# A change to a kernel

A Trainium2 kernel in Tile. Each change is traced through the code before it is run; then its result is given, and at the end why.

## The inputs

From the reference program:

~~~python
D_MODEL = 1024
BATCH = 1
SEQ = 256
DEPTH = 1
CONV_CH = D_MODEL // 2
CONV_WIDTH = 31
DA_HEADS = 4
DA_HEAD_DIM = 64
DA_V_DIM = 2 * DA_HEAD_DIM
ATTN_W = DA_HEADS * DA_V_DIM
N_BRANCH = 2
COL_CONV = 2 * CONV_CH
COL_Q = DA_HEADS * 2 * DA_HEAD_DIM
COL_K = DA_HEADS * 2 * DA_HEAD_DIM
COL_V = ATTN_W
COL_GATE = N_BRANCH * D_MODEL
IN_COLS = COL_CONV + COL_Q + COL_K + COL_V + COL_GATE
N_GROUPS = 4
EXPERTS_PER_GROUP = 8
N_EXPERTS = N_GROUPS * EXPERTS_PER_GROUP
TOP_K_IN_GROUP = 2
D_EXPERT = D_MODEL // 2
Q_BLOCK = 128
ROW_BLOCK = 128
EPS = 1e-6
HEAD_DIM = 64
GROUP_WIDTH = D_MODEL // 4
MIX_WIDTH = 4 * GROUP_WIDTH
N_GROUP_HEADS = GROUP_WIDTH // HEAD_DIM
SHORT_CONV_K = 3
DSWA_CONFIGS = ((128, 1), (512, 4), (2048, 16))
POOL_WINDOWS = (2, 4, 8, 16)
POOL_GROUP = GROUP_WIDTH // len(POOL_WINDOWS)
ROPE_THETA = 500000.0
ROPE_DIM = HEAD_DIM // 4
MEM_LEN = 256
XA_HEADS = 4
XA_HEAD_DIM = D_MODEL // XA_HEADS
D_FF = ((8 * D_MODEL // 3 + 127) // 128) * 128
def setup_inputs(seed=0):
    out = dict(first_inputs(seed))
    for name, value in second_inputs(seed + 1).items():
        if name != "x":
            out[name + "_2"] = value
    return out
def setup_inputs(seed=0):
    import zlib
    import numpy as np
    out = dict(_drawn_inputs(seed))
    spreads = {}
    factors = {'conv_ln_b': 2.8,
     'lambda_q1': 3.451,
     'b_router_group': 3.178,
     'b_router_expert': 3.179,
     'g_mix_2': 3.519,
     'b_forget_2': 64.0,
     'pool_scale_2': 8.0,
     'g_xa_2': 8.0,
     'g_mem_2': 8.0,
     'g_ffn_2': 18.015}
    for name, (base, spread) in spreads.items():
        noise = np.random.default_rng([zlib.crc32(name.encode()), seed]).standard_normal(out[name].shape)
        drawn = base * np.exp(spread * noise) if base else spread * noise
        out[name] = __import__('jax').numpy.asarray(drawn.astype(out[name].dtype))
    for name, factor in factors.items():
        out[name] = (out[name] * factor).astype(out[name].dtype)
    return out
~~~

## The kernel

This version passes the check below. Parts that the changes do not touch are left out, as marked.

~~~python
import math
from contextlib import ExitStack
import numpy as np
import concourse.bass as bass
import concourse.tile as tile
from concourse import mybir
from concourse.bass import ds
F32 = mybir.dt.float32
F32R = mybir.dt.float32r
I32 = mybir.dt.int32
AF = mybir.ActivationFunctionType
OP = mybir.AluOpType
AX = mybir.AxisListType
PSUM = bass.MemoryType.PSUM
P = 128
T = 256
D = 1024
KT = D // P
EPS = 1e-6
NEG = -1e30
N_EXP = 32
CAP = 32
CH = 4096
FF = 2816
NFF = FF // P
SLOTS = 21
K1 = 5
K2 = 6
RING = (6, 12, 17, 20, 5, 7, 12, 9)
KV_PLACE = {36: 2, 52: 2}
AHEAD = 3
LAG = 5
TAPS = 3
HEAD_STEP = 2
LAST = 12
NATURAL = 1
ATT = (2, 1)
LNY = (1, 1, 1, 1, 1, 1, 1)
SQ_ACT = 0
QN_ACT = 0
AHEAD_OF_LAST = (1, 4)
MEM_AT = 12
FILL = 1
MOE_KV = 8
MOE_AT = 6
RANK = 4
V_PLACE = 3
MIX_PART = 3
XA_PART = 4
FULL = [('w1', 8), ('w1', 9), ('w1', 11), ('w1', 13), ('w1', 15), ('w1', 17), ('w1', 19)]
NACT = 0
ACT_EVERY = 2
KV_EARLY = sum(KV_PLACE.values()) + MOE_KV
LAM_INIT = 0.8 - 0.6 * math.exp(-0.3 * 0)
class Cols:
    def __init__(self, spec):
        self.at = {}
        n = 0
        for name, w in spec:
            self.at[name] = (n, w)
            n += w
        self.n = n
PAR = Cols(
# ... lines 64 to 70 left out
CON = Cols(
# ... lines 72 to 77 left out
    def put(name, a):
        o, w = CON.at[name]
        c[:, o : o + w] = a
# ... lines 81 to 105 left out
def blocks_T(w, cols=P):
    k, n = w.shape
    b = w.reshape(k // P, P, n // cols, cols).transpose(1, 2, 0, 3)
    return b.reshape(P, -1)
def blocks_N(w):
    return w.reshape(KT, P, 512).transpose(1, 0, 2).reshape(P, -1)
def chunks(*parts):
    a = np.concatenate(parts, 1)
    n = a.shape[1] // 2048
    return np.ascontiguousarray(a.reshape(P, n, 2048).transpose(1, 0, 2))
def pack(x):
    f = {k: np.asarray(v) for k, v in x.items()}
    par = np.zeros((P, PAR.n), np.float32)
    def put(name, a):
        o, w = PAR.at[name]
        par[:, o : o + w] = a
    def chan(v):
        return v.reshape(-1, P).T
# ... lines 124 to 129 left out
    put("q_g", np.tile(f["q_norm_g"][0], 2)[:, None])
    put("k_g", np.tile(f["k_norm_g"][0], 2)[:, None])
# ... lines 132 to 145 left out
    par[:8, o] = np.tile(f["b_forget_2"][0], 2)
# ... lines 147 to 192 left out
    def __init__(self, at):
        self.at = at
    def __getitem__(self, index):
        return self.at(index[1])[:, index[2]]
class Net:
    def __init__(self, ctx, tc, io, out, probe=None):
        self.ctx, self.tc, self.nc, self.io, self.out = ctx, tc, tc.nc, io, out
        self.probe = probe or (lambda *a: None)
        self.uid = 0
        self.threads = []
        self.blocks = []
        self.splits = []
        self.staged = []
        self.before_rest = lambda: None
        self.filler = lambda: None
        self.horizon = 0
    def nm(self, base):
        self.uid += 1
        return f"{base}_{self.uid}"
    def t(self, pool, shape, tag, dt=F32, bufs=None):
        kw = {} if bufs is None else {"bufs": bufs}
        return pool.tile(shape, dt, tag=tag, name=self.nm(tag), **kw)
    def bank(self):
        return self.t(self.ps, [P, 512], "ps")
    def k1(self, dt=F32):
        return self.t(self.scratch, [P, T], "k1", dt, K1)
    def k2(self, dt=F32):
        return self.t(self.scratch, [P, 2 * T], "k2", dt, K2)
    def spawn(self, gen, delay=0):
        th = [gen, delay]
        self.threads.append(th)
        return th
    def after(self, delay, *fns):
        def run():
            for f in fns:
                f()
            return
            yield
        return self.spawn(run(), delay)
    def tick(self):
        for th in list(self.threads):
            if th[1] > 0:
                th[1] -= 1
                continue
            try:
                n = next(th[0])
                th[1] = (n or 1) - 1
            except StopIteration:
                self.threads.remove(th)
    def finish(self, *ths):
        while any(th in self.threads for th in ths):
            for th in ths:
                if th in self.threads:
                    try:
                        next(th[0])
                    except StopIteration:
                        self.threads.remove(th)
    def slot(self, dt=F32):
        i = self.free_slots.pop(0)
        return i, self.t(self.slots, [P, 2048], f"slot{i}", dt, 1)
    def again(self, slot, dt):
        i = slot[0]
        return i, self.t(self.slots, [P, 2048], f"slot{i}", dt, 1)
    def release(self, *slots):
        for s in slots:
            self.free_slots.append(s[0])
        self.pump()
    def load_next(self):
        key, src = self.coming.pop(0)
        s = self.slot()
        if key == ("w1", 0):
            for c in (slice(0, 1024), slice(1024, 2048)):
                self.nc.sync.dma_start(s[1][:, c], src[:, c])
        else:
            self.nc.sync.dma_start(s[1][:], src)
        self.loaded[key] = s
    def pump(self, limit=None):
        if limit is not None:
            self.limit = limit
        while self.coming and len(self.loaded) < self.limit and self.free_slots:
            self.load_next()
    def take(self, key):
        while key not in self.loaded:
            assert self.coming and self.free_slots, (key, len(self.loaded))
            self.load_next()
        return self.loaded[key][1]
    def done(self, key):
        self.release(self.loaded.pop(key))
    def queue(self, name, shapes):
        n = len(shapes)
        return [
            ((name, j // 2), j % 2, s, j % 2 == 1 or j == n - 1, (name == "wkv" and j < KV_EARLY) or (name, j) in FULL) for j, s in enumerate(shapes)
        ]
# ... lines 286 to 297 left out
        def low():
            self.nc.vector.tensor_tensor(lo, w, hi.bitcast(F32), OP.subtract)
            done()
        self.staged.append((low, (r(hi), r(lo)), lambda: self.release(s)))
    def complete(self):
        low, parts, release = self.staged.pop(0)
        if low:
            low()
        self.splits.append((parts, release))
    def next_block(self):
        self.fill_splits()
        if not self.splits:
            if not self.staged:
                self.split_next()
            self.complete()
        return self.splits.pop(0)
    def fill_splits(self):
        for _ in range(len(self.staged)):
            self.complete()
        while len(self.splits) + len(self.staged) < AHEAD + 1 and self.horizon > 0 and self.free_slots:
            self.split_next()
    def par(self, name, j=0, w=1):
        o, _ = PAR.at[name]
        return self.params[:, o + j : o + j + w]
    def con(self, name, j=0, w=None):
        o, n = CON.at[name]
        return self.consts[:, o + j : o + (n if w is None else j + w)]
# ... lines 325 to 339 left out
    def stat(self, st, sq, first, last):
        for tt in range(2):
            self.nc.tensor.matmul(
                st[:, tt : tt + 1], sq[:, tt * P : tt * P + P], self.ones[:, :1],
                start=first and tt == 0, stop=last, skip_group_check=True,
            )
    def rstd(self, st, n, rn):
        v = self.t(self.sm, [P, 2], "var")
        self.nc.vector.tensor_scalar(v[:], st[:, :2], 1.0 / n, EPS, OP.mult, OP.add)
        y = self.rsqrt(v[:], 2)
        self.nc.vector.tensor_copy(rn[:], y[:])
        dg = self.k1()
        for tt in range(2):
            self.nc.vector.tensor_scalar(
                dg[:, tt * P : tt * P + P], self.ident[:], y[:, tt : tt + 1], None, OP.mult
            )
        return dg
    def spread(self, dg, rb):
        pb = self.bank()
        self.nc.tensor.matmul(pb[:, :T], self.ones[:], dg[:], start=True, stop=True)
        self.nc.scalar.activation(rb[:], pb[:, :T], AF.Copy)
    def hilo(self, hi, lo, src, scale=None):
        nc = self.nc
        if scale is None:
            nc.scalar.activation(hi, src, AF.Copy)
            nc.vector.tensor_tensor(lo, src, hi.bitcast(F32), OP.subtract)
        else:
            nc.scalar.activation(hi, src, AF.Copy, scale=scale)
            nc.vector.scalar_tensor_tensor(lo, src, scale, hi.bitcast(F32), OP.mult, OP.subtract)
    def mm3(self, out, l, r, start, stop, **kw):
        mm = self.nc.tensor.matmul
        mm(out, l[0], r[0], start=start, stop=False, **kw)
        mm(out, l[0], r[1], start=False, stop=False, **kw)
        mm(out, l[1], r[0], start=False, stop=stop, **kw)
    def projT(self, out, w, h, ks, col=0, start=None, stop=None):
        for k in ks:
            a = k == ks[0] if start is None else start and k == ks[0]
            z = k == ks[-1] if stop is None else stop and k == ks[-1]
            c = slice(col, col + P)
            if len(w) == 1:
                self.nc.tensor.matmul(out, w[0][:, k, c], h[2][:, k, :], start=a, stop=z)
            else:
                self.mm3(out, (w[0][:, k, c], w[1][:, k, c]), (h[0][:, k, :], h[1][:, k, :]), a, z)
    def nextT(self, out, h):
        w, release = self.next_block()
        self.projT(out, w, h, range(KT))
        release()
    def firstT(self, out, h):
        w, release = self.next_block()
        for n, (a, b) in enumerate(((0, 0), (0, 1), (1, 0))):
            for k in range(KT):
                self.nc.tensor.matmul(out, w[a][:, k, :], h[b][:, k, :], start=n + k == 0, stop=n == 2 and k == KT - 1)
        release()
    def partT(self, outs, h, first, rest):
        ws = []
        for o in outs:
            ws.append(self.next_block())
            self.projT(o, ws[-1][0], h, first, stop=False)
            yield None
        self.before_rest()
        for i, (o, (w, release)) in enumerate(zip(outs, ws)):
            self.projT(o, w, h, rest, start=False)
            release()
            yield i
    def projN(self, outs, h):
        for b in range(4):
            w, release = self.next_block()
            for j in range(2):
                k = 2 * b + j
                for tt in range(2):
                    s = slice(tt * P, tt * P + P)
                    if len(w) == 1:
                        self.nc.tensor.matmul(outs[tt][:], h[2][:, k, s], w[0][:, j, :], start=k == 0, stop=k == 7)
                    else:
                        self.mm3(
                            outs[tt][:], (h[0][:, k, s], h[1][:, k, s]), (w[0][:, j, :], w[1][:, j, :]), k == 0, k == 7
# ... lines 416 to 418 left out
    def pair(self):
        s = [self.slot(F32R), self.slot(F32R)]
        return [a[1][:].rearrange("p (k t) -> p k t", t=T) for a in s], s
    def norm_begin(self, gname):
        n = type("Norm", (), {})()
        n.h, n.slots = self.pair()
        n.g = gname
        n.sum = self.t(self.sm, [P, T], "sq_sum", bufs=2)
        n.sq = {}
        n.rn = self.t(self.sm, [P, 2], "rn", bufs=3)
        n.rb = self.t(self.sm, [P, T], "rb", bufs=2)
        return n
    def norm_high(self, n, src, i):
        self.nc.scalar.activation(n.h[0][:, i, :], src, AF.Copy, scale=self.par(n.g, i))
        n.sq[i] = self.k1() if n.sq else n.sum
        self.nc.scalar.activation(n.sq[i][:], src, AF.Square)
    def norm_low(self, n, src, i):
        self.nc.vector.scalar_tensor_tensor(
            n.h[1][:, i, :], src, self.par(n.g, i), n.h[0][:, i, :].bitcast(F32), OP.mult, OP.subtract
        )
        if n.sq[i] is not n.sum:
            self.nc.vector.tensor_tensor(n.sum[:], n.sum[:], n.sq[i][:], OP.add)
    def norm_piece(self, n, src, i):
        self.norm_high(n, src, i)
        yield
        self.norm_low(n, src, i)
    def norm_end(self, n):
        st = self.bank()
        self.stat(st, n.sum, True, True)
        yield
        dg = self.rstd(st, D, n.rn)
        yield
        self.spread(dg, n.rb)
    def build(self):
        tc, nc, ctx = self.tc, self.nc, self.ctx
        pool = lambda n, b, **k: ctx.enter_context(tc.tile_pool(name=n, bufs=b, **k))
        self.cp = pool("cp", 1)
        self.sm = pool("sm", 2)
        self.scratch = pool("scratch", 1)
        self.slots = pool("slots", 1)
# ... lines 459 to 462 left out
        self.xT = self.cp.tile([P, KT, T], F32, name="xT")
        self.params = self.cp.tile([P, PAR.n], F32, name="params")
        self.consts = self.cp.tile([P, CON.n], F32, name="consts")
        self.ident = self.cp.tile([P, P], F32, name="ident")
        self.ones = self.cp.tile([P, P], F32, name="ones")
# ... lines 468 to 474 left out
        nc.scalar.activation(self.cp.tile([P, 1], F32, name="warm")[:], self.ones[:, :1], AF.Copy)
# ... lines 476 to 480 left out
        at = 0
# ... lines 482 to 512 left out
    def block1(self):
# ... lines 514 to 518 left out
        mm = nc.tensor.matmul
# ... lines 520 to 532 left out
        for i in range(KT):
            sq = self.k1() if i else n.sum
            act(sq[:], xT[:, i, :], AF.Square)
            if i:
                mult(n.sum[:], n.sum[:], sq[:], OP.add)
        hn, hn_slots = self.pair()
        if FULL:
            whole = self.slot()
            hn_slots.append(whole)
            hn.append(whole[1][:].rearrange("p (k t) -> p k t", t=T))
        def begin_norm():
            yield from self.norm_end(n)
            for q in range(4):
                xs = []
                for i in (2 * q, 2 * q + 1):
                    x = hn[2][:, i, :] if FULL else self.k1()[:]
                    stt(x, xT[:, i, :], self.par("g_attn", i), rb[:], OP.mult, OP.mult)
                    xs.append((i, x))
                for i, x in xs:
                    act(hn[0][:, i, :], x, AF.Copy)
# ... lines 553 to 558 left out
        sub_g = cp.tile([P, 1], F32, name="sub_g")
        nlam = cp.tile([P, 1], F32, name="nlam")
        def prepare():
# ... lines 562 to 567 left out
            self.pos = cp.tile([P, 2], I32, name="pos")
# ... lines 569 to 571 left out
            lam_s = cp.tile([P, 2], F32, name="lam_s")
# ... lines 573 to 585 left out
        def tap(i, j):
            a = acc[:, i, :]
            if j == 0:
                ts(a, y[:, i, 0:T], half_taps[:, i, 0:1], self.par("dw_b", i), OP.mult, OP.add)
            else:
                stt(a, y[:, i, j : j + T], half_taps[:, i, j : j + 1], a, OP.mult, OP.add)
        left = [4 * (31 - NACT)]
        added, last = [0], [None]
        extra = []
        def filler():
            if extra:
                extra.pop(0)()
            elif FILL:
                taps(1)
        self.filler = filler
        def taps(k):
            for _ in range(min(k, len(pending))):
                at = next((n for n, p in enumerate(pending) if p[0] != last[0]), 0)
                last[0] = pending[at][0]
                tap(*pending.pop(at))
                left[0] -= 1
        def convolve():
            while left[0] or added[0] < NACT:
                taps(TAPS)
                yield
        def tap_sums():
            s = self.slot()
            for k in range(NACT):
# ... lines 614 to 617 left out
                yield
                flat = av_slot[1][:, :1024]
                mult(flat, flat, o, OP.add)
                added[0] += 1
                if ACT_EVERY > 1:
                    yield ACT_EVERY - 1
            self.release(s)
        def gate_u(i, pa):
# ... lines 626 to 634 left out
            pending.extend((i, j) for j in range(1, 31 - NACT))
            if i == 3 and NACT:
                self.spawn(tap_sums(), 1)
        self.spawn(begin_norm(), 1)
        self.spawn(prepare(), 2)
        conv = self.spawn(convolve(), 3)
        waiting = []
        for i in range(4):
            pa = self.bank()
            for m in range(2):
                if i + m:
                    self.nextT(pa[:, m * T : m * T + T], h)
                else:
                    self.firstT(pa[:, :T], h)
                if m == 1:
                    self.spawn(gate_u(i, pa), 2 if i == 0 else 0)
                self.tick()
        self.release(*n.slots)
# ... lines 653 to 655 left out
        def keys(i):
            for _ in range(4 * KV_PLACE.get(i, 0)):
                next(self.kv)
                self.tick()
# ... lines 660 to 662 left out
        ss = cp.tile([P, 2, 2, 8], F32, name="ss")
        def normed(j, pq):
            sqs = [self.k2(), self.k2()]
            if SQ_ACT:
# ... lines 667 to 670 left out
                yield
            else:
                for tt in range(2):
                    act(sqs[tt][:], pq[tt][:], AF.Square)
# ... lines 675 to 682 left out
            if QN_ACT:
                for tt in range(2):
                    for b in range(8):
                        c = slice(64 * b, 64 * b + 64)
                        act(qn[tt][:, c], pq[tt][:, c], AF.Copy, scale=r[:, 8 * tt + b : 8 * tt + b + 1])
            else:
                for tt in range(2):
                    mult(
# ... lines 691 to 713 left out
        def keep_v():
            for tt in range(2):
                act(v[:, tt, :], pv[tt][:], AF.Copy)
# ... lines 717 to 723 left out
        s0 = cp.tile([P, 2, 4], F32, name="s0")
        def head(hd):
            mx, sums = self.t(self.sm, [P, 4], "mx"), self.t(self.sm, [P, 4], "sums")
            ps, pr = [], []
            for c in range(2):
# ... lines 729 to 731 left out
                mm(s[:, P : P + T], qT[rows, hd, P:], kT[rows, hd, :], start=True, stop=True)
                ps.append(s)
            yield
            for c in range(2):
                m = self.k2()
                for tt, sl in halves:
                    mask = self.con("causal", P, P) if tt == 0 else self.con("causal")
                    nc.vector.tensor_tensor_reduce(
                        m[:, sl], ps[c][:, sl], mask, 1.0, -3e38, OP.add, OP.max, mx[:, 2 * c + tt : 2 * c + tt + 1]
                    )
                pr.append(m)
            ts(mx[:], mx[:], -0.125, None, OP.mult)
            yield
# ... lines 745 to 770 left out
        os = cp.tile([P, 2, 4], F32, name="os")
        half_slot = lambda s: [s[1][:, 1024 * j : 1024 * j + 1024].rearrange("p (k t) -> p k t", t=T) for j in range(2)]
        def attended(a_hl):
# ... lines 774 to 778 left out
            for tt in range(2):
                nc.vector.tensor_reduce(os[:, tt, :], sqs[tt][:].rearrange("p (a b) -> p a b", a=4), AX.X, OP.add)
            flat = lambda a: a[:].rearrange("p a b -> p (a b)")
            ov, sv = flat(os), flat(s0)
            mult(ov, ov, sv, OP.mult)
            stt(ov, ov, 1.0 / P, sv, OP.mult, OP.mult)
# ... lines 785 to 808 left out
        def layer_norm(c_hl):
# ... lines 810 to 815 left out
            def centre(i):
                mult(acc[:, i, :], acc[:, i, :], mu[:], OP.subtract)
# ... lines 818 to 838 left out
            for i in range(4):
                z, th = self.k1(), self.k1()
                act(z[:], acc[:, i, :], AF.Identity, scale=half_ln[:, i : i + 1], bias=half_ln[:, 4 + i : 5 + i])
                act(th[:], z[:], AF.Tanh)
                zs.append(z)
                ths.append(th)
            yield LNY[6]
            for i in range(4):
                stt(acc[:, i, :], ths[i][:], 1.0, zs[i][:], OP.add, OP.mult)
            for i in range(4):
                self.hilo(c_hl[0][:, i, :], c_hl[1][:, i, :], acc[:, i, :])
        def gate_g(i, pg):
            act(gates(i), pg[:], AF.Tanh, scale=0.5)
        a_slot = c_slot = None
        def watch():
            nonlocal a_slot, c_slot
            self.finish(qk) if qk in self.threads else None
            heads = []
            hd = 0
            wait = 0
            while a_slot is None or c_slot is None:
                if hd < 4 and wait == 0:
                    heads.append(self.spawn(head(hd)))
                    hd += 1
                    wait = HEAD_STEP
                wait = max(wait - 1, 0)
                if a_slot is None and hd == 4 and not any(t in self.threads for t in heads):
                    self.release(qk_slot)
                    a_slot = self.slot(F32R)
                    marks["att"] = self.spawn(attended(half_slot(a_slot)))
                if c_slot is None and conv not in self.threads:
                    self.release(y_slot)
                    c_slot = self.slot(F32R)
# ... lines 872 to 875 left out
        for i in range(8):
            if i % 2 == 0:
                keys(20 + 2 * i)
            pg = self.bank()
            for m in range(2):
                self.nextT(pg[:, m * T : m * T + T], h)
                if m == 1:
                    self.after(0, lambda i=i, pg=pg: gate_g(i, pg))
                self.tick()
        self.release(*hn_slots)
        def finish(mark):
            while mark not in marks or marks[mark] in self.threads:
                self.tick()
# ... lines 889 to 892 left out
        for q in range(4):
            w, release = self.next_block()
            pg = self.bank()
            for m in range(2):
                self.projT(pg[:, m * T : m * T + T], w, a_hl, range(4), m * P)
            release()
            def gate_a(q=q, pg=pg):
                for m in range(2):
                    g = gates(2 * q + m)
                    stt(g[:, T:], g[:, T:], 1.0, pg[:, m * T : m * T + T], OP.add, OP.mult)
            self.after(0, gate_a)
            self.tick()
# ... lines 905 to 908 left out
        m_hl = [Rows(lambda i, j=j: m_slots[i // 4][1][:, (4 * j + i % 4) * T : (4 * j + i % 4) * T + T]) for j in range(2)]
        def gate_c(q, pg):
            if q == 2:
                m_slots.append(self.again(g_slots[0], F32R))
            for m in range(2):
                g = gates(2 * q + m)
                stt(g[:, :T], g[:, :T], 1.0, pg[:, m * T : m * T + T], OP.add, OP.mult)
                mult(g[:, :T], g[:, :T], g[:, T:], OP.add)
            for m in range(2):
                i = 2 * q + m
                self.hilo(m_hl[0][:, i, :], m_hl[1][:, i, :], gates(i)[:, :T])
        for q in range(4):
            w, release = self.next_block()
            pg = self.bank()
            for m in range(2):
                self.projT(pg[:, m * T : m * T + T], w, c_hl, range(4), m * P)
            release()
            self.after(0, lambda q=q, pg=pg: gate_c(q, pg))
            self.tick()
        self.filler = lambda: None
# ... lines 929 to 935 left out
        wr = self.par("w_r", 0, 288).rearrange("p (k c) -> p k c", c=36)
        def residual(i, pg):
            stt(xT[:, i, :], pg, 0.5, xT[:, i, :], OP.mult, OP.add)
            end = i == KT - 1
            sq = self.k1() if i else total
            if end:
                act(sq[:], xT[:, i, :], AF.Square)
            act(hg[:, i, :], xT[:, i, :], AF.Copy, scale=self.par("g_ffn1", i))
            if not end:
                act(sq[:], xT[:, i, :], AF.Square)
            yield 1 if i else 2
            if end:
                self.stat(st, total, True, False)
# ... lines 949 to 953 left out
        for i in range(2):
            b = self.bank()
            outs.append(b[:, :T])
        for i in self.partT(outs, m_hl, range(6), range(6, 8)):
            if i is not None:
                self.spawn(residual(i, outs[i]))
            self.tick()
        for i in range(2, 8):
            pg = self.bank()
            self.nextT(pg[:, :T], m_hl)
            self.last_residual = self.spawn(residual(i, pg[:, :T]))
            self.tick()
        self.release(*m_slots)
        self.probe("x1", xT[:])
    def route(self, pool, raw, rn, res):
# ... lines 969 to 973 left out
        mm = nc.tensor.matmul
        stt = nc.vector.scalar_tensor_tensor
        buf, used = self.k2(), [0]
        def tl(shape):
            n = shape[1] * (shape[2] if len(shape) == 3 else 1)
            a = buf[:, used[0] : used[0] + n]
            used[0] += n
            return a.rearrange("p (t e) -> p t e", t=2) if len(shape) == 3 else a
        lg = tl([P, 2, 36])
        pl = self.bank()
        for tt in range(2):
            nc.tensor.transpose(pl[:, tt * 36 : tt * 36 + 36], raw[:36, tt * P : tt * P + P], self.ident[:36, :36])
        for tt in range(2):
# ... lines 987 to 990 left out
        def first_max(val, n, rev):
            m = tl([P, 2])
            k = tl([P, 2, n])
            km = tl([P, 2])
            oh = tl([P, 2, n])
            red(m[:], val, AX.X, OP.max)
            for tt in range(2):
                stt(k[:, tt, :], val[:, tt, :], m[:, tt : tt + 1], rev, OP.is_ge, OP.mult)
            red(km[:], k[:], AX.X, OP.max)
            tt_(oh[:], k[:], km[:].unsqueeze(2).to_broadcast([P, 2, n]), OP.is_equal)
            return m, oh
        gl = lg[:, :, 0:4]
        gm, og = first_max(gl, 4, self.con("rev4"))
# ... lines 1004 to 1024 left out
        rk = pool.tile([P, 2, N_EXP], F32, name="rank")
        ts(rk[:], a[:], -1000.0, 1000.0, OP.mult, OP.add)
        stt(w1[:], w2[:], 1.0, gw[:], OP.add, OP.mult)
        nc.vector.reciprocal(w1[:], w1[:])
        ts(w1[:], w1[:], 0.5, None, OP.mult)
        tt_(w2[:], w2[:], w1[:], OP.mult)
        w = pool.tile([P, 2, N_EXP], F32, name="weight")
        for tt in range(2):
            ts(w[:, tt, :], o1[:, tt, :], w1[:, tt : tt + 1], None, OP.mult)
        for tt in range(2):
            stt(w[:, tt, :], o2[:, tt, :], w2[:, tt : tt + 1], w[:, tt, :], OP.mult, OP.add)
        yield RANK
        pr = self.bank()
        flat = a.rearrange("p t e -> p (t e)")
        mm(pr[:, 0:64], self.con("tri"), flat, start=True, stop=False, skip_group_check=True)
        mm(pr[:, 32:96], self.ones[:], flat, start=False, stop=False, skip_group_check=True)
        mm(pr[:, 64:96], self.ones[:], a[:, 0, :], start=False, stop=True, skip_group_check=True)
        tt_(rk[:], rk[:], pr[:, 0:64].rearrange("p (t e) -> p t e", t=2), OP.add)
        res["oh"] = self.one_hot(rk, 0)
        cnt = pool.tile([P, N_EXP], I32, name="cnt")
        nc.vector.tensor_copy(
            cnt[:].rearrange("p (i g) -> p i g", i=4), pr[:, 64:96].rearrange("p (g i) -> p i g", i=4)
        )
        cmax = pool.tile([P, 1], I32, name="cmax")
        red(cmax[:], cnt[:], AX.X, OP.max)
        res.update(w=w, rk=rk, cnt=cnt, cmax=cmax)
    def overflow(self, h2, w, rk, cnt, cmax):
        tc, nc = self.tc, self.nc
        mm = nc.tensor.matmul
        pool = self.cp
        top = nc.values_load(cmax[0:1, 0:1], min_val=0, max_val=T)
        with tc.If(top > CAP):
            wo = pool.tile([P, 2, N_EXP], F32, name="w_over")
            nc.vector.scalar_tensor_tensor(wo[:], rk[:], float(CAP), w[:], OP.is_ge, OP.mult)
            for i in range(4):
                self.overflow_quarter(h2, wo, cnt, i)
    def overflow_quarter(self, h2, wo, cnt, quarter):
        tc, nc = self.tc, self.nc
        mm = nc.tensor.matmul
        pool = self.sm
        with tc.For_i(0, 8, 1) as g:
            n = nc.values_load(cnt[0:1, ds(8 * quarter + g, 1)], min_val=0, max_val=T)
            with tc.If(n > CAP):
                one = pool.tile([P, 1, N_EXP], F32, name=self.nm("one"), tag="one", bufs=1)
                nc.sync.dma_start(one[:], self.io["eye"][quarter, ds(g, 1)].rearrange("o p c -> p o c"))
                we = pool.tile([P, 2], F32, name=self.nm("we"), tag="over_w", bufs=1)
                sel = pool.tile([P, 2, N_EXP], F32, name=self.nm("sel"), tag="over_sel", bufs=1)
                nc.vector.tensor_tensor(sel[:], wo[:], one[:].to_broadcast([P, 2, N_EXP]), OP.mult)
                nc.vector.tensor_reduce(we[:], sel[:], AX.X, OP.add)
                def load(j):
                    t = self.k2()
                    c = slice(512 * quarter, 512 * quarter + 512)
                    nc.sync.dma_start(t[:], self.io["we"][ds(g, 1), j, :, c].rearrange("o p c -> p (o c)"))
                    return t
                pgu = [[self.bank(), self.bank()] for _ in range(2)]
                for k in range(KT):
                    pt, hk = self.bank(), self.k2()
                    for tt in range(2):
                        nc.tensor.transpose(pt[:, tt * P : tt * P + P], h2[:, tt, k * P : k * P + P], self.ident[:])
                    nc.vector.tensor_copy(hk[:, :T], pt[:, :T])
                    for m in range(2):
# ... lines 1086 to 1112 left out
    def angles(self, pool):
# ... lines 1114 to 1116 left out
        pf = pool.tile([P, 2], F32, name="posf")
        nc.vector.tensor_copy(pf[:], self.pos[:])
        a = pool.tile([P, 2, 8], F32, name="angle")
        nc.vector.tensor_tensor(
            a[:], self.con("ifreq").unsqueeze(1).to_broadcast([P, 2, 8]), pf[:].unsqueeze(2).to_broadcast([P, 2, 8]), OP.mult
        )
        res = []
        for name, shift in (("cos", 0.25), ("sin", 0.0)):
            n = pool.tile([P, 2, 8], F32, name=name + "_n")
            r = pool.tile([P, 2, 8], F32, name=name)
# ... lines 1127 to 1135 left out
            nc.scalar.activation(r[:], r[:], AF.Sin)
            res.append(r)
        return res
    def memory_norm(self):
        nc = self.nc
        slot, nat = self.mem_slot, nat = self.slot(), self.slot()
# ... lines 1142 to 1146 left out
        ss = self.cp.tile([P, 2], F32, name="mem_ss")
        for tt in range(2):
# ... lines 1149 to 1151 left out
        self.mem_rn = self.cp.tile([P, 2], F32, name="mem_rn")
        self.mem_rb = self.cp.tile([P, T], F32, name="mem_rb")
# ... lines 1154 to 1159 left out
    def memory_keys(self):
# ... lines 1161 to 1182 left out
        def keep(n, outs):
            for tt in range(2):
                nc.scalar.activation(
                    self.mv[:, tt, n * 512 : n * 512 + 512], outs[tt][:], AF.Copy, scale=self.mem_rn[:, tt : tt + 1]
                )
        self.mv_slot = self.slot()
        self.mv = self.mv_slot[1][:].rearrange("p (a d) -> p a d", a=2)
        for n in range(2):
            outs = [self.bank(), self.bank()]
            for b in range(4):
                w, release = self.next_block()
                for j in range(2):
                    k = 2 * b + j
                    for tt in range(2):
                        ts = slice(tt * P, tt * P + P)
                        kw = dict(start=k == 0, stop=k == KT - 1)
                        if len(w) == 1:
                            nc.tensor.matmul(outs[tt][:], self.mem[:, k, ts], w[0][:, j, :], **kw)
                        else:
                            self.mm3(
                                outs[tt][:], [a[:, k, ts] for a in self.mem_hl], [a[:, j, :] for a in w], **kw
                            )
                        if not (j and tt):
                            yield
                release()
# ... lines 1208 to 1211 left out
    def memory_split(self):
        self.mem_hl, self.mem_slots = self.pair()
        for q in range(4):
            self.hilo(*[a[:, 2 * q : 2 * q + 2, :] for a in self.mem_hl], self.mem[:, 2 * q : 2 * q + 2, :])
        self.release(self.mem_slot)
    def one_hot(self, rk, g):
        oh = self.k1()
        self.nc.vector.tensor_tensor(
            oh[:].rearrange("p (t e r) -> p t e r", t=2, e=4),
            rk[:, :, 4 * g : 4 * g + 4].unsqueeze(3).to_broadcast([P, 2, 4, CAP]),
            self.con("iota").unsqueeze(1).unsqueeze(1).to_broadcast([P, 2, 4, CAP]), OP.is_equal,
        )
        return oh
    def experts(self):
        tc, nc = self.tc, self.nc
        mm = nc.tensor.matmul
        act = nc.scalar.activation
        stt = nc.vector.scalar_tensor_tensor
        tt_ = nc.vector.tensor_tensor
        xT = self.xT
        ident = self.ident[:]
        xflat = xT[:].rearrange("p i t -> p (i t)")
        hg = self.hg
        h2_slot = self.slot()
        h2 = h2_slot[1][:].rearrange("p (a d) -> p a d", a=2)
        res = {}
        def routing():
            raw = self.k1()
            act(raw[:36, :], self.logits[:36, :T], AF.Copy)
            rn = self.t(self.sm, [P, 2], "rn", bufs=3)
            v = self.t(self.sm, [P, 2], "var")
            nc.vector.tensor_scalar(v[:], self.st_ffn[:, :2], 1.0 / D, EPS, OP.mult, OP.add)
            nc.vector.tensor_copy(rn[:], self.rsqrt(v[:], 2)[:])
            res["rn"] = rn
            yield
            yield from self.route(self.cp, raw, rn, res)
        def natural():
            for q in range(4):
                tt, c = q // 2, 4 * (q % 2)
                pt = self.bank()
                for j in range(4):
                    nc.tensor.transpose(pt[:, j * P : j * P + P], hg[:, c + j, tt * P : tt * P + P], ident)
                act(h2[:, tt, c * P : c * P + 512], pt[:], AF.Copy, scale=res["rn"][:, tt : tt + 1])
                if q < 3:
                    yield
            self.release(self.hg_slot)
        self.pump(RING[2])
        self.spawn(routing(), 1)
        for i in range(4 * KV_PLACE[52]):
            next(self.kv)
            self.tick()
            if i == NATURAL:
                nat = self.spawn(natural())
        self.finish(*self.threads)
        w, rk = res["w"], res["rk"]
        self.overflow(h2, w, rk, res["cnt"], res["cmax"])
        def gather(g):
            es = slice(4 * g, 4 * g + 4)
            flat = lambda a, tt: a[:, tt * P : tt * P + P]
            oh = self.one_hot(rk, g) if g else res["oh"]
            ohw = self.k1()
            four = lambda a: a[:].rearrange("p (t e r) -> p t e r", t=2, e=4)
            tt_(four(ohw), four(oh), w[:, :, es].unsqueeze(3).to_broadcast([P, 2, 4, CAP]), OP.mult)
            xg = []
            for q in range(2):
                pg = self.bank()
                for j in range(4):
                    k = 4 * q + j
                    for tt in range(2):
                        mm(pg[:, j * P : j * P + P], h2[:, tt, k * P : k * P + P], flat(oh, tt), start=tt == 0, stop=tt == 1)
                x = self.k2()
                act(x[:], pg[:], AF.Copy)
                xg.append(x)
            ps = self.bank()
            for tt in range(2):
                nc.tensor.transpose(ps[:, tt * P : tt * P + P], flat(ohw, tt), ident)
            back = self.k1()
            act(back[:], ps[:, :T], AF.Copy)
            return xg, back
        self.pump(RING[3])
        def down(g, j):
            n, f = j // 4, j % 4
            t = self.take(("e", g, 16 + j))
            for e in range(4):
                mm(
                    pd[n][32 * e : 32 * e + 32, :], hT[:, f * P + 32 * e : f * P + 32 * e + 32],
                    t[:, 512 * e : 512 * e + 512], start=f == 0, stop=f == 3,
                )
            self.done(("e", g, 16 + j))
        nxt = gather(0)
        for g in range(8):
            xg, back = nxt
            pgu = [self.bank(), self.bank()]
            if g == MOE_AT:
                self.pump(LAST)
            for j in range(16):
                m, k = j // 8, j % 8
                t = self.take(("e", g, j))
                for e in range(4):
                    mm(
                        pgu[m][32 * e : 32 * e + 32, :], xg[k // 4][:, k % 4 * P + 32 * e : k % 4 * P + 32 * e + 32],
                        t[:, 512 * e : 512 * e + 512], start=k == 0, stop=k == 7,
                    )
                self.done(("e", g, j))
            th = self.k2()
            act(th[:], pgu[0][:], AF.Tanh, scale=0.5)
            stt(th[:], th[:], 1.0, pgu[0][:], OP.add, OP.mult)
            tt_(th[:], th[:], pgu[1][:], OP.mult)
            if g < 7:
                nxt = gather(g + 1)
            pt = self.bank()
            for f in range(4):
                nc.tensor.transpose(pt[:, f * P : f * P + P], th[:, f * P : f * P + P], ident)
            hT = self.k2()
            act(hT[:], pt[:], AF.Copy)
            pd = [self.bank(), self.bank()]
            if g == 7:
                self.release(h2_slot)
                self.pump(RING[4])
                break
            if g == MOE_AT:
                for _ in range(4 * MOE_KV):
                    next(self.kv)
                    self.tick()
                self.memory_split()
            if g == 1:
                self.cos, self.sin = self.angles(self.cp)
            for j in range(8):
                down(g, j)
            for n in range(2):
                yb = self.k2()
                act(yb[:], pd[n][:], AF.Copy)
                for q in range(2):
                    py = self.bank()
                    for i in range(2):
                        c = (2 * q + i) * P
                        mm(py[:, i * T : i * T + T], yb[:, c : c + P], back[:], start=True, stop=True)
                    s = slice((2 * n + q) * 512, (2 * n + q) * 512 + 512)
                    tt_(xflat[:, s], xflat[:, s], py[:], OP.add)
        n2 = self.n_mix = self.norm_begin("g_mix")
        def back_half(n):
            yb = self.k2()
            act(yb[:], pd[n][:], AF.Copy)
            yield
            pys = []
            for q in range(2):
                py = self.bank()
                for i in range(2):
                    c = 2 * q + i
                    mm(py[:, i * T : i * T + T], yb[:, c * P : c * P + P], back[:], start=True, stop=True)
                pys.append(py)
            yield
            for q in range(2):
                s = slice((2 * n + q) * 512, (2 * n + q) * 512 + 512)
# ... lines 1366 to 1388 left out
    def block2(self):
        self.mixers()
        self.pump(RING[5])
        self.cross()
        self.pump(RING[6])
        self.feed_forward()
    def conv3(self, y, u, taps):
        stt = self.nc.vector.scalar_tensor_tensor
        self.nc.scalar.activation(y, u, AF.Copy, scale=taps[:, 2:3])
        yield
        stt(y[:, 1:], u[:, : T - 1], taps[:, 1:2], y[:, 1:], OP.mult, OP.add)
        stt(y[:, 2:], u[:, : T - 2], taps[:, 0:1], y[:, 2:], OP.mult, OP.add)
# ... lines 1401 to 1404 left out
        def residual(i, o):
            nc.vector.tensor_tensor(xT[:, i, :], o, xT[:, i, :], OP.add)
            yield from self.norm_piece(n, xT[:, i, :], i)
# ... lines 1408 to 1419 left out
    def mixers(self):
        nc = self.nc
        mm = nc.tensor.matmul
# ... lines 1423 to 1466 left out
        def keep_v():
            for tt in range(2):
                act(v[:, tt, :], pv[tt][:], AF.Copy, scale=rn[:, tt : tt + 1])
# ... lines 1470 to 1508 left out
        den = cp.tile([P, 2, 8], F32, name="den")
        def attend(kind, hd):
# ... lines 1511 to 1525 left out
            for tt, sl in halves:
                mask = self.con("causal", P, P) if tt == 0 else (self.con("causal") if kind else dil[:, :T])
                nc.vector.tensor_tensor_reduce(p[:, sl], s[:, sl], mask, 1.0, -3e38, OP.add, OP.max, mx[:, tt : tt + 1])
            ts(mx[:], mx[:], -0.125, None, OP.mult)
            yield
            for tt, sl in halves:
                kw = {"accum_out": den[:, tt, j : j + 1]} if kind else {}
                act(p[:, sl], p[:, sl], AF.Exp, scale=0.125, bias=mx[:, tt : tt + 1], **kw)
            yield
# ... lines 1535 to 1559 left out
        for j in range(4):
# ... lines 1561 to 1565 left out
            if j < 3:
                heads.append(self.spawn(attend(0, j + 1)))
            self.tick()
        m_hl, m_slots = self.pair()
# ... lines 1570 to 1601 left out
        for i in range(2):
# ... lines 1603 to 1605 left out
            self.nextT(o, h)
            shorts.append(self.spawn(means(i, o)))
            heads.append(self.spawn(attend(1, i)))
            self.tick()
        def short(i, pa, pc):
# ... lines 1611 to 1627 left out
        for i in range(2):
            pa = self.bank()
            self.nextT(pa[:, :T], h)
            heads.append(self.spawn(attend(1, 2 + i)))
            self.tick()
            self.nextT(pa[:, T:], h)
            self.tick()
            pc = self.bank()
            self.nextT(pc[:, :T], h)
            shorts.append(self.spawn(short(i, pa, pc)))
            self.tick()
        def attended():
# ... lines 1640 to 1666 left out
        def first_products():
            self.n_xa = self.project(m_hl, "g_xa", MIX_PART, (0, 1, 6, 7), (2, 3, 4, 5))
# ... lines 1669 to 1673 left out
    def cross(self):
        nc = self.nc
        mm = nc.tensor.matmul
# ... lines 1677 to 1731 left out
        for hd in range(4):
            pq = self.bank()
            for j in range(2):
                self.nextT(pq[:, j * T : j * T + T], h)
                if hd == 0 and j == 0:
                    self.spawn(self.norm_end(n))
                if j == 1:
                    heads.append(self.spawn(head(hd, pq), 1 if hd == 0 else 0))
                self.tick()
        self.before_rest = lambda: self.finish(*heads)
# ... lines 1742 to 1748 left out
    def feed_forward(self):
# ... lines 1750 to 1785 left out
        def raise_(j):
            pu = self.bank()
            for m in range(2):
                self.nextT(pu[:, m * T : m * T + T], h)
                if j == 0 and m == 0:
                    self.spawn(self.norm_end(n))
                if m == 1:
                    ths.append(self.spawn(gated(j, pu), 1 if j == 0 else 0))
                self.tick()
        def lower(js, done=lambda i: None):
            ws, fh = [], []
            for j in js:
                ws.append(self.next_block())
                self.finish(ths[j])
                fh.append(fs.pop(j))
            for i in range(KT):
                s = slice(i * P, i * P + P)
                for j, (w, _), f in zip(js, ws, fh):
                    self.mm3(
                        acc[i // 2][:, i % 2 * T : i % 2 * T + T], (w[0][:, 0, s], w[1][:, 0, s]), (f[:, 0, :], f[:, 1, :]),
                        j == 0 and i % 2 == 0, j == NFF - 1, skip_group_check=True,
                    )
                done(i)
# ... lines 1809 to 1814 left out
        def residual(i):
            if i % 2 == 0:
                return
            for k in (i - 1, i):
                stt(xT[:, k, :], acc[k // 2][:, k % 2 * T : k % 2 * T + T], 0.5, xT[:, k, :], OP.mult, OP.add)
                sqs[k] = self.k1() if k else total
                act(sqs[k][:], xT[:, k, :], AF.Square)
            for k in (i - 3, i - 2):
                if k > 0:
                    tt_(total[:], total[:], sqs[k][:], OP.add)
# ... lines 1825 to 1836 left out
        for i in range(KT):
            if i % 2 == 0:
                outs.append(self.k2())
            act(outs[-1][:, i % 2 * T : i % 2 * T + T], xT[:, i, :], AF.Copy, scale=self.par("g_fin", i))
        dg = self.rstd(st, D, n.rn)
# ... lines 1842 to 1846 left out
def trainium_kernel(tc, io, out, probe=None):
    with ExitStack() as ctx:
        Net(ctx, tc, io, out, probe).build()
def kernel(**inputs):
# ... lines 1851 to 1854 left out
    io = {
        n[3:-5]: nc.dram_tensor(n, a.shape, mybir.dt.from_np(a.dtype), kind="ExternalInput").ap()
        for n, a in arrays.items()
    }
    out = nc.dram_tensor("out_0_dram", (D, T), F32, kind="ExternalOutput").ap()
# ... lines 1860 to 1864 left out
~~~

## The check

Each version is built for the chip and then run in the instruction-level simulator with its race detector on. The run must end, and the outputs must be finite and agree with the reference within bounds. A version can fail by a data race, a semaphore race, a deadlock, NaN or inf, wrong values, a read of memory that it has not written, or a refusal by the build. The simulator fills memory that was never written with NaN and refuses most reads of bytes that still belong to an earlier tile. Tile gives a tile its slot at its first write; tiles of one tag take their slots in the order in which the code first writes them, while other ready work may be reordered; a deadlock over slots is found when the kernel is built. The race detector takes semaphore waits and drains, with what follows from them, as order. Queue order serves between TensorE's matmuls and transposes, except in the row-tile case below; on another engine it does not order a compute instruction's write after an earlier compute instruction's read, whatever the distance. It also counts as data races, when nothing orders them, two engines on one PSUM bank and 32-partition quadrant, reads included; two matmuls from different row tiles of one tiling mode into one bank and quadrant; and two Pool instructions in which different Q7 cores both read or both write the same 16 partitions, the cores being counted from each operand's start partition. A wait on an engine's compute instruction covers its earlier compute instructions. Most reads of SBUF or PSUM bytes last written under another tensor's name are refused, padding included.

## Change 1, to the kernel above

~~~diff
--- before.py
+++ after.py
@@ -1264,30 +1264,34 @@
                 nat = self.spawn(natural())
         self.finish(*self.threads)
         w, rk = res["w"], res["rk"]
-        self.overflow(h2, w, rk, res["cnt"], res["cmax"])
-        def gather(g):
+        def one_hots(g):
             es = slice(4 * g, 4 * g + 4)
-            flat = lambda a, tt: a[:, tt * P : tt * P + P]
             oh = self.one_hot(rk, g) if g else res["oh"]
             ohw = self.k1()
             four = lambda a: a[:].rearrange("p (t e r) -> p t e r", t=2, e=4)
             tt_(four(ohw), four(oh), w[:, :, es].unsqueeze(3).to_broadcast([P, 2, 4, CAP]), OP.mult)
-            xg = []
-            for q in range(2):
-                pg = self.bank()
-                for j in range(4):
-                    k = 4 * q + j
-                    for tt in range(2):
-                        mm(pg[:, j * P : j * P + P], h2[:, tt, k * P : k * P + P], flat(oh, tt), start=tt == 0, stop=tt == 1)
-                x = self.k2()
-                act(x[:], pg[:], AF.Copy)
-                xg.append(x)
+            return oh, ohw
+        flat = lambda a, tt: a[:, tt * P : tt * P + P]
+        def gather_half(oh, q):
+            pg = self.bank()
+            for j in range(4):
+                k = 4 * q + j
+                for tt in range(2):
+                    mm(pg[:, j * P : j * P + P], h2[:, tt, k * P : k * P + P], flat(oh, tt), start=tt == 0, stop=tt == 1)
+            x = self.k2()
+            act(x[:], pg[:], AF.Copy)
+            return x
+        def gather_back(ohw):
             ps = self.bank()
             for tt in range(2):
                 nc.tensor.transpose(ps[:, tt * P : tt * P + P], flat(ohw, tt), ident)
             back = self.k1()
             act(back[:], ps[:, :T], AF.Copy)
-            return xg, back
+            return back
+        def gather(g):
+            oh, ohw = one_hots(g)
+            xg = [gather_half(oh, q) for q in range(2)]
+            return xg, gather_back(ohw)
         self.pump(RING[3])
         def down(g, j):
             n, f = j // 4, j % 4
@@ -1298,14 +1302,22 @@
                     t[:, 512 * e : 512 * e + 512], start=f == 0, stop=f == 3,
                 )
             self.done(("e", g, 16 + j))
-        nxt = gather(0)
         for g in range(8):
-            xg, back = nxt
+            if g:
+                xg, back = nxt
+            else:
+                oh, ohw = one_hots(0)
+                xg = [gather_half(oh, 0)]
+            if g == 1:
+                self.overflow(h2, w, rk, res["cnt"], res["cmax"])
             pgu = [self.bank(), self.bank()]
             if g == MOE_AT:
                 self.pump(LAST)
             for j in range(16):
                 m, k = j // 8, j % 8
+                if g == 0 and j == 4:
+                    xg.append(gather_half(oh, 1))
+                    back = gather_back(ohw)
                 t = self.take(("e", g, j))
                 for e in range(4):
                     mm(
~~~

### Trace

1. The hunks, in order.
- Hunk 1a removes `self.overflow(...)` from its place before `gather`.
- Hunk 1b splits `gather` into `one_hots` (k1 tiles `oh`, `ohw`), `gather_half` (one "ps" bank, one k2 tile `x`) and `gather_back` (one bank, k1 tile `back`). `gather(g)` keeps the same instructions and order.
- Hunk 2a removes `nxt = gather(0)`; g = 0 runs `one_hots(0)` and `gather_half(oh, 0)` only.
- Hunk 2b calls `overflow` at the head of g = 1, after `xg, back = nxt`.
- Hunk 2c runs `gather_half(oh, 1)` and `gather_back(ohw)` at g = 0, j = 4, inside the accumulation into `pgu[0]`.

2. Indices in g = 0. The matmul reads `xg[k // 4]`. For j = 0..3, k // 4 = 0, which exists. At j = 4, k = 4 needs `xg[1]`; the append stands before `self.take` in that trip, so it exists. j = 8..15 read `xg[0]`, then `xg[1]`. `back` is first read in `mm(py[...], yb[...], back[:])`, after the down products, and it is written at j = 4. `res["oh"]` was written in `route`. Every read has its writer.

3. PSUM in g = 0. `pgu[0]` opens at j = 0 with `start=k == 0` on four quadrants. At j = 4 `pg` and `ps` are new tiles while `pgu[0]` is live. Does their `start=True` clear the bits of `pgu[0]`? The Trainium skill, "PSUM — Partial Sum Buffer", states that a first matmul clears bits only in the bank holding its output. Each `bank()` is [128, 512] fp32, a whole bank, and live tiles hold different slots, so the open group survives. Live "ps" tiles: `pgu[0]`, `pg`, `ps`, then `pgu[1]` at j = 8. The size of the "ps" pool is in build, which is left out. The printed `overflow_quarter` holds four `pgu` banks plus `pt`, so at least five slots exist, and three at once fit. ScalarE reads `pg` and `ps` while TensorE writes `pgu[0]`: different banks.

4. First-write order in g = 0. "ps": `pg`(0), `pgu[0]`, `pg`(1), `ps`, `pgu[1]`. `pg`(0) frees after its ScalarE copy into a k2 tile, with at most `xg[0]` and `xg[1]` live out of K2 = 6. k1: `oh`, `ohw`, `back` = 3 of K1 = 5. No cycle forms here.

5. What is live across the moved `overflow`. At the end of g = 0's up phase, `nxt = gather(1)` wrote `xg[0]`, `xg[1]` (k2) and `back` (k1) for g = 1. Their readers are the g = 1 matmuls, after the `tc.If` block. The block is scheduled as a unit, so these tiles hold their slots throughout it. Everything else from g = 0 (`th`, `hT`, both `yb`, old `xg`, old `back`, `pd`, `py`) has its last reader before the call.
- k2 free inside the block: 6 − 2 = 4. Before the change: of the k1 and k2 tiles, the only one carried across was `res["oh"]`, so 6 were free.
- k1 free: 5 − 1 = 4, the same as before, when `res["oh"]` was held.
- "ps": the g = 1 `pgu` banks are requested after the call, so all slots are free, as before.

6. Do four k2 slots serve `overflow_quarter`? The printed lines per k: `pt, hk = self.bank(), self.k2()`, and `load(j)` takes one k2 tile per call. `hk` is written by `tensor_copy`, then `for m in range(2):` follows. If that loop makes one load per m, trip k = 0 needs `hk` plus one weight tile at a minimum, and three at most; the same holds for k = 4 and k = 7, each trip's tiles dying with its matmuls. That fits in four. The lines after `for m in range(2):`, with the gate, transposes and down products, are left out, so the peak k2 demand of the second half cannot be counted. The printed lines show no demand above four. This is the open risk: a demand of five or six would be a slot deadlock at build.

7. Values. `overflow` weights tokens with `rk >= CAP` through `wo`; the main path's `one_hot` matches `rk` against `iota` over CAP = 32 ranks, so the two sets of tokens are disjoint. Its inputs `h2`, `w`, `rk`, `cnt`, `cmax` are not written in the g loop; `h2_slot` is released only at g == 7. The lines that write its result are left out. The main path adds into `xflat`, and g = 0's add now precedes the block. Does the expert input depend on `xT` at that point? No: both paths read `h2`, formed from `hg` in `natural`. Moving an addition changes only rounding. Norm pieces for "g_mix" come after g = 7, still behind the call.

8. Threads and loads. `overflow` has no `tick()` in its printed lines, and `self.finish(*self.threads)` emptied the list. Some of the weight loads queued by `self.done` → `release` → `pump` during g = 0 are written before the block and read after it. Is that new? `self.pump(RING[2])` already issued such loads before the old call site; what orders them is the tile dependency of each reader on its `dma_start`, with one tag `slot{i}` per slot. More are now in flight (limit RING[3] = 20 of SLOTS = 21). Inside the block `load` uses `self.k2()`, not `self.slot()`, so the ring is not drawn on in the printed lines.

9. Orders gained and lost. The old block stood between routing and `gather(0)`. Without it, `tt_(four(ohw), four(oh), w...)` follows the VectorE writes of `oh` and `cmax` closely. It reads `oh` and `w` as tiles, so Tile emits the read-after-write waits. `values_load(cmax...)` reads a tile written in `route` and never rewritten. Inside the block k2 slots are reused after g = 0's `yb` readers; the release of each tile depends on all its accessors. The block's access to `xT`, if any, follows `tt_(xflat[:, s], xflat[:, s], py[:], OP.add)` on the same tile and is tracked. No new operand shape, engine or dtype appears, and no new tag grows SBUF.

10. Weighing. No fault follows from the printed lines. The riskiest new access is the k2 allocation inside the dynamic block with `xg[0]`, `xg[1]` of g = 1 held; `K2 = 6` leaves four slots, enough for `hk` and two `load` tiles. A slot deadlock from the left-out half ranks first among possible faults, and a race around the block entry second. The interleaved gather is closed by the `xg.append` before `self.take` at j = 4. The forecast is a pass, with moderate confidence.

Verdict before the run: it passes the check (chance of passing: 62 in 100).

### Result

The version deadlocked.

~~~text
DeadlockException: Deadlock detected!
Tile k2_347_2570 (needed by I-2529, BassTileConditionalBlock from kernel.py::1056) is waiting for a slot of tag 'k2' of pool 'scratch' (bufs=6); only 2 of that tag's slots are held (by k2_316_2420, k2_318_2431), but this control-flow block can't start until as many are free as its body uses.
If the tiles on a line above must be live at the same time, raise bufs= for their tag or give some of them another tag.
  line 1872, in kernel: with tile.TileContext(nc) as tc:
~~~

## Trying a fix

The message says that the block from line 1056, by count `with tc.If(top > CAP):` in `overflow`, needs a slot for k2_347_2570 and cannot start until as many "k2" slots are free as its body uses. Of 6, two are held, by k2_316_2420 and k2_318_2431; four free are too few, so the body uses five or six. The holders are likely the two `x` tiles of `gather(1)`: they are written before the call at g == 1, and their readers, group 1's matmuls, stand after it. `nxt = gather(g + 1)` at g = 0 thus crosses the moved call. Step 6 counted one trip's tiles, not the whole body's. A repair must leave no k2 tile live across the block, as in the passing version. Raising K2 would cost SBUF; gathering group 1 after the call keeps the move and the split.

~~~diff
--- before.py
+++ after.py
@@ -1304,4 +1304,7 @@
             self.done(("e", g, 16 + j))
         for g in range(8):
+            if g == 1:
+                self.overflow(h2, w, rk, res["cnt"], res["cmax"])
+                nxt = gather(1)
             if g:
                 xg, back = nxt
@@ -1309,6 +1312,4 @@
                 oh, ohw = one_hots(0)
                 xg = [gather_half(oh, 0)]
-            if g == 1:
-                self.overflow(h2, w, rk, res["cnt"], res["cmax"])
             pgu = [self.bank(), self.bank()]
             if g == MOE_AT:
@@ -1330,5 +1331,5 @@
             stt(th[:], th[:], 1.0, pgu[0][:], OP.add, OP.mult)
             tt_(th[:], th[:], pgu[1][:], OP.mult)
-            if g < 7:
+            if 0 < g < 7:
                 nxt = gather(g + 1)
             pt = self.bank()
~~~

At the call, group 0's `xg`, `th`, `hT` and both `yb` have had their last readers in code before it, so all six k2 slots can come free, and no k1 tile or bank of the groups crosses either. Group 1 still gets `nxt` before it is read; groups 2 to 7 are unchanged. What remains is a left-out line of the body meeting the weight loads in flight or the earlier addition into `xT`; both are tracked by tile, so a pass is likely. Chance of passing: 85 in 100.

The patched version passed the check.

The patched version passed, which confirms that clearing "k2" at the call ends the deadlock; it was not run on a chip. The patch cures the fault and gives up placing `gather(1)` before group 0's down products. "A repair must leave no k2 tile live" is unproven: by the cause's own "five or six", a body using five would allow one held tile. The holders' identity was called likely; their numbers 316 and 318 support it. `nm` counts every tile named through `t`, and in `gather(1)` one `bank()` stands between the two `x` tiles, whereas in group 0 the `pgu` banks also come between them.

## Why change 1 failed

The deciding rule comes from the message: a control-flow block cannot start until as many slots of a tag are free as its body uses. A tile written before the block and read after it keeps its slot until those readers have run; where they stay behind the block and fewer slots are left free than its body uses, the block and the later readers wait for each other.

In the original kernel the call stood before `gather(0)`; of the k1 and k2 tiles in the printed lines, only the k1 tile `res["oh"]` crossed it.

On a chip. The build stops while the instructions are being ordered, so no program exists and nothing reaches a chip.

The trace in hindsight. Step 6 went wrong. Step 5 had correctly found "k2 free inside the block: 6 − 2 = 4". Step 6 then counted tiles live at once, "The printed lines show no demand above four", and laid the risk on the left-out half. It assumed without checking that a `tc.If` body takes slots one by one, as straight code does.

The printed `for k in range(KT):` with `pt, hk = self.bank(), self.k2()` already makes eight k2 requests. The message does not say how the body's use is counted, so it does not settle whether the printed lines alone exceed four. Step 10 repeated the error with "leaves four slots, enough for `hk` and two `load` tiles", though it ranked a slot deadlock first among possible faults.

To carry over. When a call holding a `tc.If` block is moved, or a tile's write or read is moved across such a block, list the tiles written before it and read after it, and compare the free slots of each tag with the slots the whole body uses for tiles first written in it, all of which must be free when the block starts. A body that requests a tag at least bufs times likely leaves no room for a tile of that tag held across the block.
